# A change to a kernel

A Trainium2 kernel in raw Bass. Each change is traced through the code before it is run; then its result is given, and at the end why.

## The inputs

From the reference program:

~~~python
D_MODEL = 1024
BATCH = 1
SEQ = 1024
DEPTH = 2
DEC_BATCH = 8
DEC_SEQ = 1
PAST_LEN = 4096
PAGE_SIZE = 128
N_MIXERS = 2
N_CONV_LAYERS = (DEPTH + 1) // 2
N_ATTN_LAYERS = DEPTH // 2
CONV_WIDTH = 3
N_HEADS = 8
QK_NOPE_DIM = 128
QK_ROPE_DIM = 64
V_HEAD_DIM = 128
Q_LORA_RANK = 384
KV_LORA_RANK = 256
D_FF = 2816
ROPE_THETA = 10000.0
RMS_EPS = 1e-6
Q_BLOCK = 128
N_MOD = 6
ATTN_SCALE = (QK_NOPE_DIM + QK_ROPE_DIM) ** -0.5
kernel_name = 'hybrid_shortconv_mla_convffn_step'
~~~

The reference program's inputs, by name, type and shape:

~~~text
x_prompt: float32 [1, 1024, 1024]
x_sample: float32 [8, 1, 1024]
cache_kv_latent: float32 [1, 320, 128, 256]
cache_k_rope: float32 [1, 320, 128, 64]
state_mixconv: float32 [1, 8, 2, 1024]
state_ffnconv: float32 [2, 8, 2, 2816]
page_table: int32 [8, 32]
c_prompt: float32 [1, 1024]
c_sample: float32 [8, 1024]
mod_w: float32 [2, 1024, 6144]
mod_b: float32 [2, 6144]
norm_mix_pre: float32 [2, 1024]
norm_mix_post: float32 [2, 1024]
norm_ffn_pre: float32 [2, 1024]
norm_ffn_post: float32 [2, 1024]
sc_w_in: float32 [1, 1024, 3072]
sc_conv_w: float32 [1, 3, 1024]
sc_w_out: float32 [1, 1024, 1024]
mla_w_qa: float32 [1, 1024, 384]
mla_qa_norm: float32 [1, 384]
mla_w_qb: float32 [1, 384, 1536]
mla_w_kva: float32 [1, 1024, 320]
mla_kv_norm: float32 [1, 256]
mla_w_kvb: float32 [1, 256, 2048]
mla_w_o: float32 [1, 1024, 1024]
ffn_w_in: float32 [2, 1024, 5632]
ffn_conv_w: float32 [2, 3, 2816]
ffn_conv_b: float32 [2, 2816]
ffn_w_out: float32 [2, 2816, 1024]
~~~

## The kernel

This version passes the check below. Parts that the changes do not touch are left out, as marked.

~~~python
from contextlib import ExitStack, contextmanager
import numpy as np
import concourse.bass as bass
from concourse import mybir
F32 = mybir.dt.float32
F32R = mybir.dt.float32r
BF16 = mybir.dt.bfloat16
I32 = mybir.dt.int32
ALU = mybir.AluOpType
ACT = mybir.ActivationFunctionType
AX = mybir.AxisListType
P = 128
D = 1024
KD = D // P
TP = 1024
NS = 8
T = TP + NS
KT_TOK = TP // P
F = 2816
KF = F // P
UC, NU = T // 3, 3
PL = TP - (NU - 1) * UC
RB = UC // 4
H = 8
DN, DR, DV = 128, 64, 128
# ... lines 26 to 30 left out
EPS = 1e-6
SCALE = float(DN + DR) ** -0.5
NEG = -1e30
# ... lines 34 to 40 stand in the diff
    def __init__(self, slot, done, before, kt, loads):
        self.slot, self.done, self.before, self.kt, self.loads = slot, done, before, kt, loads
def block_plan():
    last, loads = [0] * 9, [0] * 9
    blocks, first = [], {}
    def add(stage, slots, kts, dmas=None):
        first[stage] = len(blocks)
        for n, (s, kt) in enumerate(zip(slots, kts)):
            loads[s] += 16 * (dmas[n] if dmas else 1)
            blocks.append(Block(s, len(blocks) + 1, last[s], kt, loads[s]))
            last[s] = len(blocks)
    resident = [5, 6, 7, 8, 0, 1, 2, 3]
    after = [4, 5] + [n % 5 for n in range(2 * KF - 2 + NU * KD * len(PARTS22))]
# ... lines 54 to 63 left out
class Tally:
    def __init__(self, n=0):
        self.n, self.loops = n, []
    def __call__(self, more=0):
        value = self.n + more
        for i, per in self.loops:
            value = i * per + value
        return value
    def add(self, k=1):
        self.n += k
def wait(eng, sem, value):
    if isinstance(value, int) and value <= 0:
        return
    eng.wait_ge(sem, value)
@contextmanager
def loop(eng, trips, per):
    entry = {t: t.n for t in per}
    with eng.Fori(0, trips) as i:
        for t, k in per.items():
            t.loops.append((i, k))
        yield i
    for t, k in per.items():
        assert t.n - entry[t] == k, (t.n - entry[t], k)
        t.n += (trips - 1) * k
        t.loops.pop()
def build(nc, ins, outs):
# ... lines 90 to 98 left out
        at = room[0]
# ... lines 100 to 102 left out
    def at(name, shape, off, dt=F32):
        assert name not in names
        names.add(name)
        return nc.alloc_sbuf_tensor_at(name, shape, dt, offset=off, align_bytes=8)
    T4, U4 = T * 4, UC * 4
    WB = KD * P * 4
    A_H = arena(2 * KD * T4)
    A_U = arena(38528)
    A_W = arena(4 * 2 * WB)
    A_A = arena(2 * KF * U4)
    A_C = arena(11136)
    A_S = arena(2752)
    assert room[0] <= nc.sbuf_usable_end, (room[0], nc.sbuf_usable_end)
    A_M, A_MW, A_MA = A_U, A_U + KD * T4, A_U + KD * T4 + 9 * WB
    xT = at("xT", [P, KD, T], A_U)
# ... lines 118 to 133 left out
    off = A_U + 2 * KD * U4 + 2 * WB
# ... lines 135 to 138 left out
    def small(name, shape, dt=F32):
        n = int(np.prod(shape[1:])) * (2 if dt == BF16 else 4)
        off = c0[0]
        c0[0] += (n + 31) // 32 * 32
        assert c0[0] <= A_S, name
        return at(name, shape, off, dt)
    modv = small("modv", [P, 2 * MODS * KD, MLANES])
    vec = small("vec", [P, 4, P])
    ident = small("ident", [P, P])
# ... lines 148 to 150 left out
    prev_mix = small("prev_mix", [P, KD, NS])
    prev_ffn = small("prev_ffn", [P, 2, KF, NS])
    sqx = [small("sqx0", [P, UC]), at("sqx1", [P, UC], A_S)]
    ss_x = at("ss_x", [P, UC], A_S + U4)
    tmp_s = small("tmp_s", [P, KD, NS])
    root_t = small("root_t", [P, 3, 4 * NU])
# ... lines 157 to 187 stand in the diff
    qn_hi = at("qn_hi", [P, KQ, T], A_M + KQ * T4, F32R)
    sqm = [at(f"sqm{i}", [P, T], A_M + (2 * KQ + i) * T4) for i in range(2)]
    kvbV = at("kvbV", [P, KC, H, DV], A_M + 2 * KQ * T4)
    kno = at("kno", [P, H, TP], A_M)
    v_sb = at("v_sb", [P, H, KT_TOK, DV], A_H)
    qno = at("qno", [P, H, T], A_H + KT_TOK * D * 4)
    assert KT_TOK * D * 4 + H * T4 <= 2 * KD * T4
    wn_hi = at("wn_hi", [P, KQ, H, DN], A_MW, F32R)
    off = slots_at[1]
# ... lines 197 to 203 left out
    off = A_MW
# ... lines 205 to 216 left out
    off = A_A + KQ * H * (DN + DR) * 4
    assert A_A - A_MA + KQ * H * (DN + DR) * 4 + 3 * T4 <= H * T4
    rsm = at("rsm", [P, T], off)
    off = A_MA
# ... lines 221 to 230 left out
    off = A_S
# ... lines 232 to 250 left out
    off = A_MW + KC * KTB + KTB // 2
# ... lines 252 to 255 left out
    off = kT_at[1] + KC * KTB + KTB // 2
# ... lines 257 to 263 left out
    off = (off + 31) // 32 * 32
# ... lines 265 to 267 left out
    with ExitStack() as ctx:
        ps = ctx.enter_context(nc.psum_tensor("ps", [P, 8, 512], F32))
        def bank(b):
            return ps[:, b, :]
        def upset(s):
            return ps[:, 3 * s:3 * s + NU, 0:UC]
        rs, stat_b = ps[:, 2, 0:UC], ps[0:RB, 2, UC:UC + 4]
        def chunked(ap):
            return ap.rearrange("p (c n) -> p c n", c=NU)
        def sem(name):
# ... lines 278 to 289 stand in the diff
        a_e, mul_done, conv_done, act_done = sem("a_e"), sem("mul_done"), sem("conv_done"), sem("act_done")
        g_ready, g_out = sem("g_ready"), [sem("g_out0"), sem("g_out1")]
# ... lines 292 to 295 left out
        so_added, sx_ready, sx_added = sem("so_added"), sem("sx_ready"), sem("sx_added")
        stat_ready, var_ready, root_ready = sem("stat_ready"), sem("var_ready"), sem("root_ready")
        inv_ready, rs_ready, invm_ready, rsm_ready = sem("inv_ready"), sem("rs_ready"), sem("invm_ready"), sem("rsm_ready")
        xc_in, t_done, x_new, x_out = sem("xc_in"), sem("t_done"), sem("x_new"), sem("x_out")
        u_ready, hh_ready, h_ready = sem("u_ready"), sem("hh_ready"), sem("h_ready")
# ... lines 301 to 341 left out
        def up_cols(c):
            return slice(c * UC, (c + 1) * UC)
        def ring(j):
            return bank(3 + j % 5)
        def kt_part(m, j):
# ... lines 347 to 352 stand in the diff
        AL0 = {"so": 0, "d0": 2, "op": 8, "d1": 11}
        def parts_of(d):
# ... lines 355 to 407 left out
        def _(sp):
            def load(n, src):
                k = blocks[n]
                wait(sp, w_done, k.before)
# ... lines 412 to 419 stand in the diff
            vrows(0, 123, kv_norm.rearrange("l (m p) -> (l m) p", p=P))
            for n, v in enumerate((n_mix_pre, n_mix_post, n_ffn_pre, n_ffn_post)):
                vrows(1, 16 * n, v.rearrange("l (m p) -> (l m) p", p=P))
            vrows(1, 64, ffn_conv_b.rearrange("l (m p) -> (l m) p", p=P))
            for l in range(2):
# ... lines 425 to 441 stand in the diff
                if d % 2 == 0:
                    for m in range(KD):
                        load(n + m, src[:, :, m * P:(m + 1) * P])
# ... lines 445 to 450 left out
            def load_ffn(l):
                n = first[f"f{l}"]
                for f in range(KF):
# ... lines 454 to 456 left out
            for f in range(KD):
# ... lines 458 to 466 stand in the diff
            for m in range(KC):
                load(n1 + m, block_cols(w_kva, m * P))
            src = w_kva.rearrange("(k p) m -> p k m", p=P)
            k = blocks[n1 + 2]
            wait(sp, w_done, k.before)
# ... lines 472 to 475 left out
            sp.wait_ge(h_ready, 3 * NU)
            sp.dma_start(wq_raw[:].rearrange("p k h n -> p k (h n)"), w_qb.rearrange("(k p) m -> p k m", p=P)
                         ).then_inc(wq_in, 16)
            for g in range(2):
                sp.dma_start(tabC[g * DR:(g + 1) * DR, :], rope_tab[0:DR, :]).then_inc(tab_in, 16)
                sp.dma_start(tabS[g * DR:g * DR + DR // 2, :], rope_tab[DR + DR // 2:P, :]).then_inc(tab_in, 16)
                sp.dma_start(tabS[g * DR + DR // 2:(g + 1) * DR, :], rope_tab[DR:DR + DR // 2, :]).then_inc(tab_in, 16)
# ... lines 483 to 485 left out
            sp.wait_ge(qn_r, NU)
# ... lines 487 to 508 left out
        def _(pool):
# ... lines 510 to 554 left out
            def down_moves(d):
# ... lines 556 to 566 left out
                pool.wait_ge(h_ready, NU * (d + 1) + 1)
# ... lines 568 to 572 left out
                store_x(d, 1)
# ... lines 574 to 580 stand in the diff
            load_act(0, 0)
            load_act(0, 1)
            store_tail(D, mix_p, mix_s[:, 1, :], 2)
# ... lines 584 to 637 left out
            for c in range(NU):
                for t0, n in y_tiles(c):
                    pool.wait_ge(yt_ea, yt + 1)
                    pool.wait_ge(yt_ed, yt + 1)
                    dst = y_sample if t0 == PL and c == NU - 1 else y_prompt[c * UC + t0:c * UC + t0 + n, :]
# ... lines 643 to 653 left out
            pool.wait_ge(state_out, 16 * 3)
# ... lines 655 to 657 left out
        def _(act):
            split = [0]
            def hi_to(n):
                while split[0] <= min(n, len(blocks) - 1):
                    k = blocks[split[0]]
                    act.wait_ge(raw_ready[k.slot], k.loads)
                    act.activation(w_hi[k.slot][:, 0:k.kt, :], w_raw[k.slot][:, 0:k.kt, :], ACT.Copy
                                   ).then_inc(hi_ready, 1)
                    split[0] += 1
# ... lines 667 to 692 stand in the diff
            def square_x(j, m, src, tiles):
                wait(act, x_new, KD * j + m + 1 - KD * NU if j >= NU else 0)
                wait(act, sx_added, 7 * j + max(1, m - 2) if m >= 2 else 7 * j - 1 + m)
                act.activation(tiles[m % 2][:], src[:, m, :], ACT.Square).then_inc(sx_ready, 1)
            def h_round(j, m, u, b):
                c = j % NU
                act.wait_ge(u_ready, KD * j + m + 1)
                if m == 0 and c == NU - 1:
                    act.activation(h_hi[:, :, TP:T], u[:, :, PL:UC], ACT.Copy)
                n = UC if c < NU - 1 else PL
                act.activation(h_hi[:, m, c * UC:c * UC + n], u[:, m, 0:n], ACT.Identity, bias=b[:, m, 0:1]
# ... lines 704 to 717 stand in the diff
                v, n = o_ready(d, c, m)
                act.wait_ge(v, n)
                i = KD * c + m
                if i == 0 and d != 2:
                    stage = ("sc", "f0", None, "f1")[d]
                    act.wait_ge(tail_out, 32 * (d + 1 if d < 2 else 3))
                    for u in range(2):
                        act.wait_ge(g_out[u], 8 * (UP0[stage] + (KF if d else KD)))
# ... lines 726 to 728 left out
                wait(act, so_added, k + max(1, m - 2) if m >= 2 else k - 1 + m)
# ... lines 730 to 732 left out
            def act_hi_group(d, i):
                c, k0, k1 = groups_of(d)[i]
                g = AL0[DOWN[d]] + i
                hi, _, raw = act_at(d, c, k0, k1)
# ... lines 737 to 740 left out
            def down8(d):
# ... lines 742 to 744 left out
                B = mod(l, 3)
# ... lines 746 to 790 left out
            def down22(d):
# ... lines 792 to 795 left out
                B = mod(1, 0)
# ... lines 797 to 842 left out
            def gate_hi(stage, f, dst):
                act.wait_ge(g_ready, UP0[stage] + f + 1)
                act.activation(dst[:, f, :], g_sb[f % 2][:, 0:UC], ACT.Copy).then_inc(gh_ready, 1)
            def conv_in(stage, f, n, parity):
                k = blocks[n]
                act.wait_ge(w_done, k.done)
                wait(act, conv_done, UP0[stage] + f)
                act.activation(chunked(a_sb[:, 2:2 + T]), upset(parity), ACT.Copy).then_inc(a_e, 1)
            hi_to(2)
            for f in range(KD):
                b = first["sc"] + 3 * f
                hi_to(b + 4)
                if f == 0:
# ... lines 856 to 863 stand in the diff
                act.preload_act_table(ACT.Silu)
                stage, n0 = f"f{l}", first[f"f{l}"]
                for f in range(KF):
                    b = n0 + 2 * f
                    hi_to(b + 3)
# ... lines 869 to 878 left out
            def square_root_m(n, k):
                act.wait_ge(varm_ready, n)
                act.activation(t_root[:, 0:k], t_var[:, 0:k], ACT.Sqrt).then_inc(rootm_ready, 1)
# ... lines 882 to 937 left out
            def vk_out(j, dst):
                act.wait_ge(vk_mm, j + 1)
                src = ring(j) if len(dst.shape) == 2 else ring(j).rearrange("p (h n) -> p h n", n=DV)
# ... lines 941 to 1022 left out
            act.activation(ovs[:], bank(0)[:, 0:H * NS].rearrange("p (h b) -> p h b", h=H), ACT.Copy).then_inc(ov_e, 1)
# ... lines 1024 to 1027 left out
        def _(dve):
            steps = Tally()
            split = [0]
            def step(ins):
                ins.then_inc(dve_step, 1)
                steps.add()
            def settle():
                dve.wait_ge(dve_step, steps())
            def lo_to(n):
                while split[0] <= min(n, len(blocks) - 1):
                    k = blocks[split[0]]
                    dve.wait_ge(hi_ready, k.done)
                    dve.tensor_tensor(w_lo[k.slot][:, 0:k.kt, :], w_raw[k.slot][:, 0:k.kt, :],
                                      w_hi[k.slot][:, 0:k.kt, :].bitcast(F32), ALU.subtract
                                      ).then_inc(w_ready, 1)
# ... lines 1043 to 1090 stand in the diff
                step(dve.tensor_tensor(w, dst, v, ALU.mult))
# ... lines 1092 to 1098 stand in the diff
                dve.wait_ge(root_ready, q)
                newton(4, inv_ready)
            def rs_in(q):
                dve.wait_ge(rs_ready, q)
            def add_squares(n, m, dst, tiles, sem_):
                wait(dve, sem_, n + m - 1)
                dve.tensor_tensor(dst[:], (tiles[0] if m == 1 else dst)[:], tiles[m % 2][:], ALU.add).then_inc(sem_, 1)
            def add_x(j, m, tiles):
                dve.wait_ge(sx_ready, KD * j + m + 1)
                add_squares(7 * j, m, ss_x, tiles, sx_added)
            def add_o(d, c, m):
# ... lines 1110 to 1128 stand in the diff
            def h_low(j, u, B, ms):
                c = j % NU
                n = UC if c < NU - 1 else PL
                for m in ms:
# ... lines 1133 to 1138 left out
                    if m == KD - 1:
                        ins.then_inc(h_ready, 1)
# ... lines 1141 to 1149 left out
            def scale_tiles(d, c, G, ms):
                n = UC if c < NU - 1 else PL
                t = 24 * d + KD * c
                for m in ms:
                    dve.scalar_tensor_tensor(o_sb[:, m, 0:n], o_sb[:, m, 0:n], G[:, m, 0:1], rs[:, 0:n],
                                             ALU.mult, ALU.mult).then_inc(t_done, 1)
                dve.wait_ge(xc_in, 16 * (NU * d + c + 1))
# ... lines 1157 to 1169 stand in the diff
            def act_lo_group(d, i):
                c, k0, k1 = groups_of(d)[i]
# ... lines 1172 to 1178 left out
            def down8(d, kt, t0):
                b, l, j0 = first[DOWN[d]], d // 2, NU * (d + 1)
                G, A, B = mod(l, 2), mod(l, 4), mod(l, 3)
# ... lines 1182 to 1236 left out
            def down22(d, t0):
# ... lines 1238 to 1240 left out
                G, A, B = mod(l, 5), mod(1, 1), mod(1, 0)
# ... lines 1242 to 1315 left out
            def gate(stage, f, n, parity):
                k = blocks[n]
                dve.wait_ge(w_done, k.done)
                wait(dve, g_out[f % 2], 8 * UP0[stage] + 16 * (f // 2))
                dve.tensor_tensor(chunked(g_sb[f % 2][:]), chunked(y_sb[:]), upset(parity), ALU.mult).then_inc(g_ready, 1)
# ... lines 1321 to 1324 left out
            def conv_start(h):
                dve.wait_ge(h_ready, h)
# ... lines 1327 to 1331 left out
            for f in range(KD):
                b = first["sc"] + 3 * f
                if f:
                    gate("sc", f - 1, b - 1, 1 - f % 2)
# ... lines 1336 to 1341 stand in the diff
                dve.tensor_tensor(chunked(a_sb[:, 2:2 + T]), chunked(a_sb[:, 2:2 + T]), upset(1 - f % 2), ALU.mult
                                  ).then_inc(mul_done, 1)
                lo_to(b + 5)
# ... lines 1345 to 1350 stand in the diff
            dve.sem_inc(tail_ready, 1)
            gate_low("sc", KD - 1, act8_hi, act8_lo)
            down8(0, KD, 0)
            def up(l):
                stage, n0 = f"f{l}", first[f"f{l}"]
                conv_start(NU * (2 * l + 2))
                for f in range(KF):
                    b = n0 + 2 * f
                    if f:
                        dve.wait_ge(act_done, l * KF + f)
# ... lines 1361 to 1367 left out
                dve.wait_ge(act_done, l * KF + KF)
                gate(stage, KF - 1, first[f"d{l}"] - 1, 1)
                dve.wait_ge(g_ready, UP0[stage] + KF)
# ... lines 1371 to 1542 left out
            dve.sem_inc(cmb_dve, 1)
# ... lines 1544 to 1549 left out
            dve.sem_inc(cmb_dve, 1)
# ... lines 1551 to 1557 left out
        def _(pe):
# ... lines 1559 to 1626 stand in the diff
                                    skip_group_check=True)
                return ins
            def spread(out, k0):
                for t in range(4):
# ... lines 1631 to 1636 stand in the diff
                token_sums(stat_b, ss_x).then_inc(stat_ready, 1)
            def stat_o(q, d, c):
                pe.wait_ge(so_added, 7 * (NU * d + c + 1))
                wait(pe, var_ready, q - 1)
                token_sums(stat_b, ss_o).then_inc(stat_ready, 1)
            def spread_x(q, d, c):
                pe.wait_ge(inv_ready, q)
                pe.wait_ge(t_done, 24 * d + KD * (c + 1))
                spread(rs, 0).then_inc(rs_ready, 1)
            def spread_o(q, d, c):
                pe.wait_ge(inv_ready, q)
                if d < 3 or c == 0:
                    pe.wait_ge(u_ready, KD * (NU * (d + 1) + c))
                else:
                    pe.wait_ge(t_done, 24 * d + KD * c)
# ... lines 1652 to 1662 stand in the diff
                    pe.matmul(o, w_hi[k.slot][:, t, :], h_hi[:, t, up_cols(c)], start=t == 0, stop=False)
                    pe.matmul(o, w_hi[k.slot][:, t, :], h_lo[:, t, up_cols(c)], start=False, stop=False)
                    ins = pe.matmul(o, w_lo[k.slot][:, t, :], h_hi[:, t, up_cols(c)], start=False, stop=t == KD - 1)
# ... lines 1666 to 1675 left out
            def out_tile(d, c, m, between):
# ... lines 1677 to 1681 left out
                for n, (k0, k1) in enumerate(parts):
# ... lines 1683 to 1691 left out
                    hi, lo, _ = act_at(d, c, k0, k1)
# ... lines 1693 to 1747 left out
            def ahead(d, a, v):
                h = NU * (d + 1)
                pe.wait_ge(h_ready, h + 2)
                wait(pe, o_e, 24 * d + 16 + 4)
# ... lines 1752 to 1757 left out
                pe.wait_ge(h_ready, h + 3)
# ... lines 1759 to 1761 left out
            for c in range(NU):
# ... lines 1763 to 1778 stand in the diff
                ahead(2 * l, b, b + 1)
                for f in range(1, KF):
# ... lines 1781 to 1790 left out
            def spread_m(n):
# ... lines 1792 to 1795 left out
                else:
                    pe.wait_ge(lat_r, 1)
                    wait(pe, qn_t, n - 3)
# ... lines 1799 to 1913 left out
            def scores(n):
# ... lines 1915 to 1922 left out
                for b in range(i // 4 + 1):
# ... lines 1924 to 1926 left out
                    if b == i // 4:
                        pe.matmul(out[:, k1 - P:k1], ident_b[:], mask_b[:], start=False, stop=False,
                                  skip_group_check=True)
# ... lines 1930 to 1977 left out
            def decode_scores(m):
# ... lines 1979 to 1984 left out
                for k in range(KC):
                    for g in range(4):
                        pe.matmul(rows(g), qlat[:, k, b, :], kT[z][k][:, g * 512:(g + 1) * 512], start=k == 0, stop=False,
                                  skip_group_check=True)
# ... lines 1989 to 2036 left out
            for k in range(KC):
                o = bank(3)[:, k * NS * H:(k + 1) * NS * H]
                pe.matmul(o, lat_row[:, k * P:(k + 1) * P], e_diag[:].rearrange("p b h -> p (b h)"), start=True, stop=False,
                          skip_group_check=True)
# ... lines 2041 to 2063 left out
def rope_table():
    half = DR // 2
# ... lines 2066 to 2070 left out
def kernel(**inputs):
# ... lines 2072 to 2074 left out
    arrays, ins, outs = {}, [], []
    for name in _INS:
# ... lines 2077 to 2082 left out
        ins.append(nc.dram_tensor(f"in_{name}", a.shape, mybir.dt.from_np(a.dtype), kind="ExternalInput").ap())
    arrays["in_rope"] = rope_table()
    ins.append(nc.dram_tensor("in_rope", (P, T), F32, kind="ExternalInput").ap())
    for name, shape in _OUTS:
        outs.append(nc.dram_tensor(f"out_{name}", shape, F32, kind="ExternalOutput").ap())
# ... lines 2088 to 2090 left out
~~~

## The check

Each version is built for the chip and then run in the instruction-level simulator with its race detector on. The run must end, and the outputs must be finite and agree with the reference within bounds. A version can fail by a data race, a semaphore race, a deadlock, NaN or inf, wrong values, a read of memory that it has not written, or a refusal by the build. The simulator fills memory that was never written with NaN and refuses most reads of bytes that still belong to an earlier tile.

## Change 1, to the kernel above

~~~diff
--- before.py
+++ after.py
@@ -34,7 +34,8 @@
 TAIL = 2 + NS
 MODS = 6
 MLANES = 1 + NS
-MB = 512
+MH = 3 * D
+MG = MH // 8
 PARTS8 = [(0, 8)]
 PARTS22 = [(0, 8), (8, 16), (16, 22)]
 class Block:
@@ -157,31 +158,35 @@
     t_var, t_root, t_inv = root_t[0:RB, 0, :], root_t[0:RB, 1, :], root_t[0:RB, 2, :]
     rows16 = small("rows16", [P, 2 * NS], I32)
     part8 = small("part8", [P, 1], I32)
+    csT = small("csT", [P, KD, MLANES])
     VA, VB = vec[:, 0, :], vec[:, 1, :]
     v_modb, v_scw, v_qan, v_kvn = VA[:, 0:96], VA[:, 96:120], VA[:, 120:123], VA[:, 123:125]
     v_norm = VB[:, 0:64]
     v_cb = VB[:, 64:108]
     x_in = at("x_in", [P, KT_TOK, D], A_H)
-    mod_raw = [at(f"mod_raw{b}", [P, KD, MB], A_H + KT_TOK * D * 4 + b * KD * MB * 4) for b in range(2)]
-    off = A_A
+    mod_raw = [at(f"mod_raw{b}", [P, MH], o + i * MH * 4)
+               for b, (o, i) in enumerate(((A_W, 0), (A_W, 1), (A_H + KT_TOK * D * 4, 0), (A_H + KT_TOK * D * 4, 1)))]
+    mod_late = [at(f"mod_late{b}", [P, MH], A_A + 2 * KD * U4 + b * MH * 4) for b in range(3)]
+    u8 = at("u8", [P, KD, UC], A_A)
+    sqs = [at(f"sqs{i}", [P, UC], A_A + KD * U4 + i * U4) for i in range(2)]
+    off = A_A + KD * U4 + 2 * U4
+    mrow = [at("mrow0", [P, 2, MG], off)]; off += 2 * MG * 4
     xs_in = at("xs_in", [NS, D], off); off += D * 4
     c_in = at("c_in", [MLANES, D], off); off += D * 4
     packs = at("packs", [P, 4, P], off); off += 4 * P * 4
     mix_in = at("mix_in", [2 * NS, D], off); off += D * 4
     ffn_in = at("ffn_in", [2 * NS, 2, F], off); off += 2 * F * 4
     csil = at("csil", [MLANES, D], off); off += D * 4
-    csT = at("csT", [P, KD, MLANES], off); off += 512
     ptmp = at("ptmp", [P, KF, NS], off); off += 1024
-    mrow = [at(f"mrow{i}", [MLANES, MB], off + i * MB * 4) for i in range(2)]; off += 2 * MB * 4
     assert off <= A_A + 2 * KF * U4
-    u8 = at("u8", [P, KD, UC], A_A)
-    sqs = [at(f"sqs{i}", [P, UC], A_A + KD * U4 + i * U4) for i in range(2)]
     off = A_U
     a_sb = at("a_sb", [P, 2 + T], off); off += (2 + T) * 4 + 24
     y_sb = at("y_sb", [P, T], off); off += T4
     g_sb = [at(f"g_sb{i}", [P, T], off + i * T4) for i in range(2)]; off += 2 * T4
     tail = at("tail", [P, KF, TAIL], off); off += KF * TAIL * 4 + 16
     tail_t = at("tail_t", [TAIL, F], A_U)
+    off = (off + 31) // 32 * 32
+    mrow.append(at("mrow1", [P, 2, MG], off)); off += 2 * MG * 4
     assert off <= slots_at[4] and F * 4 <= 3 * T4
     q_raw = at("q_raw", [P, KQ, T], A_M)
     qn_lo = at("qn_lo", [P, KQ, T], A_M, F32R)
@@ -278,12 +283,12 @@
             return ctx.enter_context(nc.semaphore(name))
         const_ready = sem("const_ready")
         vec_in, c_loaded, mix_loaded, ffn_loaded = sem("vec_in"), sem("c_loaded"), sem("mix_loaded"), sem("ffn_loaded")
-        x_loaded, xs_loaded, state_out = sem("x_loaded"), sem("xs_loaded"), sem("state_out")
+        x_loaded, xs_loaded, state_out = [sem("x_loaded0"), sem("x_loaded1")], sem("xs_loaded"), sem("state_out")
         csil_ready = sem("csil_ready")
         setup_t, setup_e = sem("setup_t"), sem("setup_e")
-        xt_t, xt_e = sem("xt_t"), sem("xt_e")
-        mod_loaded = [sem("mod_loaded0"), sem("mod_loaded1")]
-        mod_mm, mrow_e = sem("mod_mm"), sem("mrow_e")
+        xt_t, xt_ea, xt_ed = sem("xt_t"), sem("xt_ea"), sem("xt_ed")
+        mod_loaded = [sem(f"mod_loaded{b}") for b in range(4)]
+        mod_mm, mod_ea, mod_ed = sem("mod_mm"), sem("mod_ea"), sem("mod_ed")
         mod_t, mod_done = sem("mod_t"), sem("mod_done")
         raw_ready = [sem(f"raw_ready{i}") for i in range(9)]
         hi_ready, w_ready, w_done = sem("hi_ready"), sem("w_ready"), sem("w_done")
@@ -347,6 +352,21 @@
             if j < 8:
                 return kT[m % 2][j // 4][:, (j % 4) * 512:(j % 4 + 1) * 512]
             return kTr[m % 2][:, (j - 8) * 512:(j - 7) * 512]
+        def mod_tile(j):
+            if j < KD:
+                return mod_raw[j % 4], j % 4, 16 * (j // 4 + 1)
+            b = (j - KD) % 3
+            return mod_late[b], b, 32 + 16 * ((j - KD) // 3 + 1)
+        def mod_src(j):
+            h, k = j // KD, j % KD
+            return mod_w[h // 2][k * P:(k + 1) * P, h % 2 * MH:(h % 2 + 1) * MH]
+        MOD_STEPS = {p: (KD + 2 * i, KD + 2 * i + 1) for i, p in enumerate((1, 2, 3, 4, 6, 7, 8, 9, 11, 12, 13, 14))}
+        MOD_PART = {j: p for p, js in MOD_STEPS.items() for j in js}
+        MOD_TURN = {5: 1, 10: 2, 15: 3}
+        def modg(h, b):
+            return modv[:, h * 24 + 12 * b:h * 24 + 12 * (b + 1), :].rearrange("p (g i) c -> p i g c", g=4)
+        def modb(h, b):
+            return v_modb[:, h * 24 + 12 * b:h * 24 + 12 * (b + 1)].rearrange("p (g i) -> p i g", g=4)
         blocks, first = block_plan()
         UP0 = {"sc": 0, "f0": KD, "f1": KD + KF}
         DOWN = ["so", "d0", "op", "d1"]
@@ -412,8 +432,24 @@
                 sp.dma_start(w_raw[k.slot][:, 0:k.kt, :], src).then_inc(raw_ready[k.slot], 16)
             def vrows(t, r0, src):
                 sp.dma_start(packs[r0:r0 + src.shape[0], t, :], src).then_inc(vec_in, 16)
+            def load_mod(j):
+                dst, b, _ = mod_tile(j)
+                if KD <= j < KD + 3:
+                    sp.wait_ge(setup_e, 3)
+                    sp.wait_ge(mod_mm, KD)
+                if j >= KD + 3:
+                    sp.wait_ge(mod_mm, j - 2)
+                elif 4 <= j < KD:
+                    sp.wait_ge(mod_mm, j - 3)
+                sp.dma_start(dst[:], mod_src(j)).then_inc(mod_loaded[b], 16)
             sp.dma_start(c_in[0:1, :], c_prompt).then_inc(c_loaded, 16)
             sp.dma_start(c_in[1:MLANES, :], c_sample).then_inc(c_loaded, 16)
+            for z in range(2):
+                sp.dma_start(x_in[:, 4 * z:4 * z + 4, :], x_prompt[512 * z:512 * z + 512, :].rearrange("(t p) d -> p t d", p=P)
+                             ).then_inc(x_loaded[z], 16)
+            sp.dma_start(xs_in[:], x_sample).then_inc(xs_loaded, 16)
+            for j in range(4):
+                load_mod(j)
             vrows(0, 0, mod_b.rearrange("l (m p) -> (l m) p", p=P))
             vrows(0, 96, sc_conv_w.rearrange("k (m p) -> (k m) p", p=P))
             vrows(0, 120, qa_norm.rearrange("l (m p) -> (l m) p", p=P))
@@ -425,17 +461,9 @@
                 vrows(2 + l, 0, ffn_conv_w[l].rearrange("k (m p) -> (k m) p", p=P))
             sp.dma_start(mix_in[:], state_mix.rearrange("b k d -> (b k) d")).then_inc(mix_loaded, 16)
             sp.dma_start(ffn_in[:], state_ffn.rearrange("l b k d -> (b k) l d")).then_inc(ffn_loaded, 16)
-            sp.dma_start(x_in[:], x_prompt.rearrange("(t p) d -> p t d", p=P)).then_inc(x_loaded, 16)
-            sp.dma_start(xs_in[:], x_sample).then_inc(xs_loaded, 16)
-            mods = Tally(1)
-            for l in range(2):
-                with loop(sp, MODS, {mods: 2}) as i:
-                    for b in range(2):
-                        c = sp.snap(i * (2 * MB) + b * MB)
-                        sp.wait_ge(mod_mm, mods())
-                        mods.add()
-                        sp.dma_start(mod_raw[b][:], mod_w[l][:, bass.ds(c, MB)].rearrange("(k p) m -> p k m", p=P)
-                                     ).then_inc(mod_loaded[b], 16)
+            for j in range(4, KD):
+                load_mod(j)
+            sp.wait_ge(mod_mm, 6)
             def load_down(d, w):
                 src = w.rearrange("(k p) m -> p k m", p=P)
                 n = first[DOWN[d]]
@@ -458,9 +486,15 @@
                 for u, c in enumerate((D, 2 * D, 0)):
                     n = 3 * f + u
                     if n == 4:
+                        for j in range(KD, KD + 3):
+                            load_mod(j)
                         sp.wait_ge(h_ready, NU)
                         sp.wait_ge(x_saved, 16 * NU)
                     load(n, block_cols(sc_w_in, c + f * P))
+                    for j in range(KD + 3, 4 * KD):
+                        if MOD_PART[j - 3] + 5 == n:
+                            load_mod(j)
+            sp.wait_ge(mod_mm, 4 * KD)
             load_down(0, sc_w_out)
             load_ffn(0)
             n1 = first["m1"]
@@ -574,7 +608,8 @@
                 pool.wait_ge(h_ready, NU * (d + 1) + 2)
                 load_x(d, 2)
                 store_x(d, 2)
-            pool.wait_ge(xt_e, 2 * (KT_TOK + 1))
+            pool.wait_ge(xt_ea, KT_TOK + 1)
+            pool.wait_ge(xt_ed, KT_TOK + 1)
             for c in range(NU):
                 pool.dma_start(x_d[c], xT[:, :, up_cols(c)]).then_inc(x_saved, 16)
             store_g("sc", KD)
@@ -667,26 +702,14 @@
             act.preload_act_table(ACT.Silu)
             act.wait_ge(c_loaded, 32)
             act.activation(csil[:], c_in[:], ACT.Silu).then_inc(csil_ready, 1)
-            n = 0
             for t in range(KT_TOK + 1):
                 w = P if t < KT_TOK else NS
-                for half in range(2):
-                    act.wait_ge(xt_t, n + 1)
-                    act.activation(xT[:, 4 * half:4 * half + 4, t * P:t * P + w],
-                                   bank(5 + n % 3).rearrange("p (k t) -> p k t", k=4)[:, :, 0:w], ACT.Copy
-                                   ).then_inc(xt_e, 1)
-                    n += 1
-            mms, turned = Tally(2), Tally(-2)
-            def mod_evac():
-                for b in range(2):
-                    act.wait_ge(mod_mm, mms(1))
-                    wait(act, mod_t, turned(1))
-                    mms.add()
-                    turned.add()
-                    act.activation(mrow[b][:], bank(b)[0:MLANES, :], ACT.Copy).then_inc(mrow_e, 1)
-            mod_evac()
-            with loop(act, 2 * MODS - 1, {mms: 2, turned: 2}):
-                mod_evac()
+                act.wait_ge(xt_t, 2 * t + 1)
+                act.activation(xT[:, 0:4, t * P:t * P + w], bank(3 + 2 * t % 3).rearrange("p (k t) -> p k t", k=4)[:, :, 0:w],
+                               ACT.Copy).then_inc(xt_ea, 1)
+            def mod_evac(h):
+                act.wait_ge(mod_mm, KD * (h + 1))
+                act.activation(mrow[h > 0][:, 0, :], bank(6)[:, 0:MG], ACT.Copy).then_inc(mod_ea, 1)
             def root(q):
                 act.wait_ge(var_ready, q)
                 act.activation(t_root[:, 0:4], t_var[:, 0:4], ACT.Sqrt).then_inc(root_ready, 1)
@@ -704,14 +727,17 @@
                                ).then_inc(hh_ready, 1)
             def mod(l, kind):
                 return modv[:, (l * MODS + kind) * KD:(l * MODS + kind + 1) * KD, :]
-            act.wait_ge(xt_e, 2 * (KT_TOK + 1))
             act.preload_act_table(ACT.Sqrt)
+            act.wait_ge(xt_ea, KT_TOK + 1)
+            act.wait_ge(xt_ed, KT_TOK + 1)
             for c in range(NU):
                 for m in range(KD):
                     square_x(c, m, xT[:, :, up_cols(c)], sqs)
-                root(c + 1)
-                if c == 0:
-                    hi_to(1)
+            act.wait_ge(var_ready, NU)
+            act.activation(t_root, t_var, ACT.Sqrt).then_inc(root_ready, NU)
+            mod_evac(0)
+            hi_to(1)
+            for c in range(NU):
                 for m in range(KD):
                     h_round(c, m, u8, mod(0, 0))
             def out_tile(d, c, m):
@@ -856,8 +882,14 @@
                     act.wait_ge(x_saved, 16 * NU)
                 else:
                     gate_hi("sc", f - 1, act8_hi)
+                if f == 5:
+                    mod_evac(3)
                 conv_in("sc", f, b, f % 2)
+                if f == 3:
+                    mod_evac(2)
                 hi_to(b + 5)
+                if f == 1:
+                    mod_evac(1)
             gate_hi("sc", KD - 1, act8_hi)
             down8(0)
             def up(l):
@@ -1043,48 +1075,53 @@
                     split[0] += 1
             dve.wait_ge(rows_ready, 1)
             dve.tensor_scalar(part8[:], part8[:], 4, None, ALU.arith_shift_right).then_inc(rows_ready, 1)
+            step(dve.memset(ps[:, 6:8, :], 0.0))
+            settle()
+            dve.sem_inc(setup_e, 1)
             dve.wait_ge(setup_t, 1)
-            for t, r in enumerate((125, 108, 66, 66)):
-                step(dve.tensor_copy(vec[:, t, 0:r], bank(0)[:, t * P:t * P + r]))
-            dve.wait_ge(setup_t, 2)
             dve.tensor_copy(csT[:], bank(1)[:, 0:KD * MLANES].rearrange("p (k c) -> p k c", k=KD)).then_inc(setup_e, 1)
-            settle()
-            def taps(b, kt, w, dst):
-                state = bank(b)[:, 0:kt * 2 * NS].rearrange("p (m b k) -> p m b k", m=kt, b=NS)
+            for t in range(KT_TOK + 1):
+                w = P if t < KT_TOK else NS
+                dve.wait_ge(xt_t, 2 * t + 2)
+                dve.tensor_copy(xT[:, 4:8, t * P:t * P + w],
+                                bank(3 + (2 * t + 1) % 3).rearrange("p (k t) -> p k t", k=4)[:, :, 0:w]).then_inc(xt_ed, 1)
+            def taps(src, kt, w, dst):
+                state = src.rearrange("p (m b k) -> p m b k", m=kt, b=NS)
                 for k, out in ((0, dst), (1, ptmp[:, 0:kt, :])):
                     step(dve.tensor_tensor(out, state[:, :, :, k],
                                            w[:, k * kt:(k + 1) * kt].unsqueeze(2).to_broadcast([P, kt, NS]), ALU.mult))
                 settle()
                 step(dve.tensor_tensor(dst, dst, ptmp[:, 0:kt, :], ALU.add))
                 settle()
-            dve.wait_ge(setup_t, 3)
-            taps(2, KD, v_scw, prev_mix[:])
-            for l in range(2):
-                dve.wait_ge(setup_t, 4 + l)
-                taps(3 + l, KF, vec[:, 2 + l, :], prev_ffn[:, l])
-            dve.sem_inc(setup_e, 1)
-            mods = Tally()
-            with loop(dve, MODS, {mods: 4}) as i:
-                for b in range(4):
-                    mods.add()
-                    dve.wait_ge(mod_t, mods())
-                    m0 = i * 16 + 4 * b
-                    dve.tensor_tensor(modv[:, bass.ds(m0, 4), :],
-                                      bank(2 + b % 2)[:, 0:4 * MLANES].rearrange("p (m c) -> p m c", m=4),
-                                      v_modb[:, bass.ds(m0, 4)].unsqueeze(2).to_broadcast([P, 4, MLANES]),
-                                      ALU.add).then_inc(mod_done, 1)
-            dve.wait_ge(mod_done, 4 * MODS)
+            def vectors_in():
+                dve.wait_ge(setup_t, 2)
+                for t, r in enumerate((125, 108, 66, 66)):
+                    step(dve.tensor_copy(vec[:, t, 0:r], bank(0)[:, t * P:t * P + r]))
+                settle()
+                dve.wait_ge(setup_t, 5)
+                taps(bank(2)[:, 0:2 * NS * KD], KD, v_scw, prev_mix[:])
+                for l, src in enumerate((bank(2)[:, P:P + 2 * NS * KF], bank(1)[:, P:P + 2 * NS * KF])):
+                    taps(src, KF, vec[:, 2 + l, :], prev_ffn[:, l])
+                dve.sem_inc(setup_e, 1)
             def mod(l, kind):
                 return modv[:, (l * MODS + kind) * KD:(l * MODS + kind + 1) * KD, :]
             def gain(n, l):
                 return v_norm[:, (2 * n + l) * KD:(2 * n + l + 1) * KD].unsqueeze(2).to_broadcast([P, KD, MLANES])
-            for l in range(2):
-                for s in range(2):
-                    step(dve.scalar_tensor_tensor(mod(l, 3 * s + 1), mod(l, 3 * s + 1), 1.0, gain(2 * s, l),
-                                                  ALU.add, ALU.mult))
-                    step(dve.tensor_tensor(mod(l, 3 * s + 2), mod(l, 3 * s + 2), gain(2 * s + 1, l), ALU.mult))
-            settle()
-            def newton(k, sem_):
+            def mod_evac(h):
+                dve.wait_ge(mod_mm, KD * (h + 1))
+                dve.tensor_copy(mrow[h > 0][:, 1, :], bank(7)[:, 0:MG]).then_inc(mod_ed, 1)
+            def mod_finish(h):
+                l, s = h // 2, h % 2
+                dve.wait_ge(mod_t, h + 1)
+                for b in range(2):
+                    dve.tensor_tensor(modg(h, b), bank(6 + b)[:, 0:MG].rearrange("p (i g w) -> p i g w", g=4, w=32)[:, :, :, 0:MLANES],
+                                      modb(h, b).unsqueeze(3).to_broadcast([P, 3, 4, MLANES]), ALU.add).then_inc(mod_done, 1)
+                dve.wait_ge(mod_done, 2 * (h + 1))
+                step(dve.scalar_tensor_tensor(mod(l, 3 * s + 1), mod(l, 3 * s + 1), 1.0, gain(2 * s, l),
+                                              ALU.add, ALU.mult))
+                step(dve.tensor_tensor(mod(l, 3 * s + 2), mod(l, 3 * s + 2), gain(2 * s + 1, l), ALU.mult))
+                settle()
+            def newton(k, sem_, by=1):
                 dst, v, w = t_inv[:, 0:k], t_var[:, 0:k], t_root[:, 0:k]
                 step(dve.reciprocal(dst, w))
                 settle()
@@ -1092,7 +1129,7 @@
                 settle()
                 step(dve.scalar_tensor_tensor(w, w, -0.5, dst, ALU.mult, ALU.mult))
                 settle()
-                dve.scalar_tensor_tensor(dst, w, 1.5, dst, ALU.add, ALU.mult).then_inc(sem_, 1)
+                dve.scalar_tensor_tensor(dst, w, 1.5, dst, ALU.add, ALU.mult).then_inc(sem_, by)
             def inv_root(q):
                 dve.wait_ge(stat_ready, q)
                 dve.tensor_scalar(t_var[:, 0:4], stat_b, 1.0 / D, EPS, ALU.mult, ALU.add).then_inc(var_ready, 1)
@@ -1110,19 +1147,19 @@
                 if m:
                     dve.wait_ge(o_e, 24 * d + KD * c + m + 1)
                     add_squares(7 * (NU * d + c), m, ss_o, sq, so_added)
-            def modulate_s(j, x, u, A, B):
+            def modulate_s(j, x, u, A, B, rs):
                 step(dve.tensor_tensor(tmp_s[:], x[:, :, -NS:], A[:, :, 1:MLANES], ALU.mult))
                 settle()
                 step(dve.tensor_tensor(tmp_s[:], tmp_s[:], rs[:, PL:UC].unsqueeze(1).to_broadcast([P, KD, NS]), ALU.mult))
                 settle()
                 step(dve.tensor_tensor(u[:, :, PL:UC], tmp_s[:], B[:, :, 1:MLANES], ALU.add))
                 settle()
-            def modulate(j, x, u, A, B):
+            def modulate(j, x, u, A, B, rs=rs):
                 c = j % NU
                 n = UC
                 if c == NU - 1:
                     n = PL
-                    modulate_s(j, x, u, A, B)
+                    modulate_s(j, x, u, A, B, rs)
                 for m in range(KD):
                     dve.scalar_tensor_tensor(u[:, m, 0:n], x[:, m, 0:n], A[:, m, 0:1], rs[:, 0:n], ALU.mult, ALU.mult
                                              ).then_inc(u_ready, 1)
@@ -1157,13 +1194,21 @@
                 for m in ms:
                     dve.wait_ge(t_done, t + m + 1)
                     dve.tensor_tensor(xc[:, m, 0:n], xc[:, m, 0:n], o_sb[:, m, 0:n], ALU.add).then_inc(x_new, 1)
-            dve.wait_ge(xt_e, 2 * (KT_TOK + 1))
             for c in range(NU):
+                wait(dve, stat_ready, c)
                 for m in range(1, KD):
                     add_x(c, m, sqs)
-                inv_root(c + 1)
+            dve.wait_ge(stat_ready, NU)
+            dve.tensor_scalar(t_var, ps[0:RB, 2, UC:UC + 4 * NU], 1.0 / D, EPS, ALU.mult, ALU.add).then_inc(var_ready, NU)
+            dve.wait_ge(root_ready, NU)
+            newton(4 * NU, inv_ready, NU)
+            vectors_in()
+            mod_evac(0)
+            mod_finish(0)
+            for c in range(NU):
                 rs_in(c + 1)
-                modulate(c, xT[:, :, up_cols(c)], u8, mod(0, 1), mod(0, 0))
+                wait(dve, h_ready, c)
+                modulate(c, xT[:, :, up_cols(c)], u8, mod(0, 1), mod(0, 0), bank((2, 5, 2)[c])[:, 0:UC])
                 if c == 0:
                     lo_to(1)
                 h_low(c, u8, mod(0, 0), range(KD))
@@ -1336,6 +1381,12 @@
                 lo_to(b + 4)
                 if f:
                     gate_low("sc", f - 1, act8_hi, act8_lo)
+                if f == 2:
+                    mod_finish(1)
+                if f == 3:
+                    mod_evac(2)
+                if f == 5:
+                    mod_evac(3)
                 dve.wait_ge(a_e, f + 1)
                 k = blocks[b + 1]
                 dve.wait_ge(w_done, k.done)
@@ -1345,6 +1396,12 @@
                 dve.wait_ge(mul_done, f + 1)
                 conv("sc", f, v_scw, KD, prev_mix)
                 dve.wait_ge(conv_done, f + 1)
+                if f == 1:
+                    mod_evac(1)
+                if f == 3:
+                    mod_finish(2)
+                if f == 5:
+                    mod_finish(3)
             gate("sc", KD - 1, first["so"] - 1, (KD - 1) % 2)
             dve.wait_ge(g_ready, KD)
             settle()
@@ -1559,68 +1616,36 @@
             def trans(out, in_):
                 r = in_.shape[0]
                 return pe.transpose(out, in_, ident[0:r, 0:r])
-            pe.sem_inc(mod_mm, 2)
-            pe.wait_ge(const_ready, 5)
-            pe.wait_ge(vec_in, 16 * 11)
-            for t, r in enumerate((125, 108, 66, 66)):
-                ins = trans(bank(0)[:, t * P:t * P + r], packs[0:r, t, :])
-            ins.then_inc(setup_t, 1)
-            pe.wait_ge(csil_ready, 1)
-            for k in range(KD):
-                ins = trans(bank(1)[:, k * MLANES:(k + 1) * MLANES], csil[:, k * P:(k + 1) * P])
-            ins.then_inc(setup_t, 1)
-            pe.wait_ge(mix_loaded, 16)
-            for k in range(KD):
-                ins = trans(bank(2)[:, k * 2 * NS:(k + 1) * 2 * NS], mix_in[:, k * P:(k + 1) * P])
-            ins.then_inc(setup_t, 1)
-            pe.wait_ge(ffn_loaded, 16)
-            for l in range(2):
-                for k in range(KF):
-                    ins = trans(bank(3 + l)[:, k * 2 * NS:(k + 1) * 2 * NS], ffn_in[:, l, k * P:(k + 1) * P])
-                ins.then_inc(setup_t, 1)
-            pe.wait_ge(x_loaded, 16)
-            pe.wait_ge(xs_loaded, 16)
-            for n in range(2 * (KT_TOK + 1)):
-                t, half = n // 2, n % 2
-                wait(pe, xt_e, n - 2)
-                for k in range(4):
-                    c = (4 * half + k) * P
-                    src = x_in[:, t, c:c + P] if t < KT_TOK else xs_in[:, c:c + P]
-                    w = P if t < KT_TOK else NS
-                    ins = trans(bank(5 + n % 3)[:, k * P:k * P + w], src)
-                ins.then_inc(xt_t, 1)
-            pe.wait_ge(setup_e, 2)
-            mods, evacs, turns = [Tally(), Tally()], Tally(), Tally()
-            def mod_product(b):
-                mods[b].add(16)
-                pe.wait_ge(mod_loaded[b], mods[b]())
-                wait(pe, mrow_e, evacs(-1))
-                evacs.add()
-                for k in range(KD):
-                    ins = pe.matmul(bank(b)[0:MLANES, :], csT[:, k, :], mod_raw[b][:, k, :],
-                                    start=k == 0, stop=k == KD - 1)
+            def mod_product(j):
+                src, b, n = mod_tile(j)
+                h, k = j // KD, j % KD
+                pe.wait_ge(mod_loaded[b], n)
+                if k == 0:
+                    wait(pe, mod_done, 2 * h)
+                for g in range(8):
+                    ins = pe.matmul(bank(6 + g // 4)[32 * (g % 4):32 * (g % 4) + MLANES, 0:MG], csT[:, k, :],
+                                    src[:, g * MG:(g + 1) * MG], start=k == 0, stop=k == KD - 1, skip_group_check=True)
                 ins.then_inc(mod_mm, 1)
-            def mod_turn(b):
-                pe.wait_ge(mrow_e, turns(1))
-                wait(pe, mod_done, turns(-1))
-                turns.add()
-                for m in range(4):
-                    ins = pe.matmul(bank(2 + b)[:, m * MLANES:(m + 1) * MLANES], mrow[b][:, m * P:(m + 1) * P],
-                                    ident[0:MLANES, 0:MLANES], start=True, stop=True)
+            def mod_turn(h):
+                pe.wait_ge(mod_ea, h + 1)
+                pe.wait_ge(mod_ed, h + 1)
+                for b in range(2):
+                    for i in range(3):
+                        ins = trans(bank(6 + b)[:, i * P:(i + 1) * P], mrow[h > 0][:, b, i * P:(i + 1) * P])
                 ins.then_inc(mod_t, 1)
-            mod_product(0)
-            mod_product(1)
-            mod_turn(0)
-            mod_product(0)
-            mod_turn(1)
-            mod_product(1)
-            mod_turn(0)
-            with loop(pe, 2 * MODS - 2, {mods[0]: 16, mods[1]: 16, evacs: 2, turns: 2}):
-                mod_product(0)
-                mod_turn(1)
-                mod_product(1)
-                mod_turn(0)
-            mod_turn(1)
+            def mods_after(p):
+                for j in MOD_STEPS.get(p, ()):
+                    mod_product(j)
+                if p in MOD_TURN:
+                    mod_turn(MOD_TURN[p])
+            def first_stat(c):
+                pe.wait_ge(sx_added, 7 * (c + 1))
+                token_sums(ps[0:RB, 2, UC + 4 * c:UC + 4 * c + 4], ss_x).then_inc(stat_ready, 1)
+            def first_spread(c):
+                pe.wait_ge(inv_ready, NU)
+                if c == 2:
+                    pe.wait_ge(u_ready, KD)
+                spread(bank((2, 5, 2)[c])[:, 0:UC], 4 * c).then_inc(rs_ready, 1)
             def token_sums(out, src):
                 for t in range(src.shape[1] // RB):
                     ins = pe.matmul(out[:, t:t + 1], src[:, t * RB:(t + 1) * RB], ones[:, 0:1], start=True, stop=True,
@@ -1631,6 +1656,55 @@
                     ins = pe.matmul(out[:, t * RB:(t + 1) * RB], t_inv[:, k0 + t:k0 + t + 1].to_broadcast([RB, P]),
                                     ident[0:RB, 0:RB], start=True, stop=True, skip_group_check=True)
                 return ins
+            pe.wait_ge(const_ready, 5)
+            pe.wait_ge(csil_ready, 1)
+            for k in range(KD):
+                ins = trans(bank(1)[:, k * MLANES:(k + 1) * MLANES], csil[:, k * P:(k + 1) * P])
+            ins.then_inc(setup_t, 1)
+            for n in range(2 * (KT_TOK + 1)):
+                t, half = n // 2, n % 2
+                if n in (0, 8):
+                    pe.wait_ge(x_loaded[n // 8], 16)
+                if n == 2 * KT_TOK:
+                    pe.wait_ge(xs_loaded, 16)
+                if n >= 3:
+                    pe.wait_ge((xt_ea, xt_ed)[(n - 3) % 2], (n - 3) // 2 + 1)
+                for k in range(4):
+                    c = (4 * half + k) * P
+                    src = x_in[:, t, c:c + P] if t < KT_TOK else xs_in[:, c:c + P]
+                    w = P if t < KT_TOK else NS
+                    ins = trans(bank(3 + n % 3)[:, k * P:k * P + w], src)
+                ins.then_inc(xt_t, 1)
+            pe.wait_ge(setup_e, 2)
+            mod_product(0)
+            first_stat(0)
+            mod_product(1)
+            mod_product(2)
+            first_stat(1)
+            mod_product(3)
+            first_stat(2)
+            pe.wait_ge(vec_in, 16 * 11)
+            for t, r in enumerate((125, 108, 66, 66)):
+                ins = trans(bank(0)[:, t * P:t * P + r], packs[0:r, t, :])
+            ins.then_inc(setup_t, 1)
+            mod_product(4)
+            mod_product(5)
+            pe.wait_ge(var_ready, NU)
+            pe.wait_ge(mix_loaded, 16)
+            for k in range(KD):
+                ins = trans(bank(2)[:, k * 2 * NS:(k + 1) * 2 * NS], mix_in[:, k * P:(k + 1) * P])
+            ins.then_inc(setup_t, 1)
+            pe.wait_ge(ffn_loaded, 16)
+            for l in range(2):
+                for k in range(KF):
+                    ins = trans(bank(2 - l)[:, P + k * 2 * NS:P + (k + 1) * 2 * NS], ffn_in[:, l, k * P:(k + 1) * P])
+                ins.then_inc(setup_t, 1)
+            mod_product(6)
+            mod_product(7)
+            mod_turn(0)
+            pe.wait_ge(setup_e, 3)
+            for c in range(NU):
+                first_spread(c)
             def stat_x(q, j):
                 pe.wait_ge(sx_added, 7 * (j + 1))
                 wait(pe, var_ready, q - 1)
@@ -1652,11 +1726,6 @@
                 spread(rs, 0).then_inc(rs_ready, 1)
             def q_post(d, c):
                 return NU + 6 * d + (2 * c if d < 3 else c) + 1
-            for c in range(NU):
-                stat_x(c + 1, c)
-                pe.wait_ge(inv_ready, c + 1)
-                wait(pe, u_ready, KD * c)
-                spread(rs, 0).then_inc(rs_ready, 1)
             def product(n, o, c, between=None):
                 k = blocks[n]
                 for t in range(KD):
@@ -1763,16 +1832,21 @@
                 pe.wait_ge(h_ready, c + 1)
                 up_part(b, 0, [c])
                 up_part(b + 1, 1, [c])
+            mods_after(1)
             pe.wait_ge(a_e, 1)
             up_part(b + 2, 0, range(NU))
+            mods_after(2)
             for f in range(1, KD):
                 p, n = f % 2, b + 3 * f
                 pe.wait_ge(mul_done, f)
                 up_part(n, p, range(NU))
+                mods_after(3 * f)
                 pe.wait_ge(g_ready, f)
                 up_part(n + 1, 1 - p, range(NU))
+                mods_after(3 * f + 1)
                 pe.wait_ge(a_e, f + 1)
                 up_part(n + 2, p, range(NU))
+                mods_after(3 * f + 2)
             down(0, KD, 1, 0)
             def ffn(l):
                 b, u0 = first[f"f{l}"], UP0[f"f{l}"]
~~~

### Trace

1. Diff in order.
   - MB becomes MH = 3072 and MG = 384.
   - csT moves to the small area. `mod_raw` is four [P, 3072] tiles, `mod_late` three more, mrow0 is in A_A and mrow1 in A_U.
   - x_loaded splits by half, xt_e splits by engine, and mod_loaded has four entries. mod_ea and mod_ed are new.
   - Helpers map the 32 weight tiles j (h = j//8, k = j%8).
   - SP reorders its loads and interleaves `load_mod`. Pool waits on both xt semaphores.
   - ACT and DVE share the xT evacuation. The statistics of three chunks are batched. `mod_evac`/`mod_finish` enter the sc loop.
   - PE accumulates the modulation in banks 6 and 7.

2. Space. U4 = 1376. In A_A: u8 0..11008, sqs ..13760, mrow0 ..16832, xs_in ..20928, c_in ..25024, packs ..27072, mix_in ..31168, ffn_in ..53696, csil ..57792, ptmp ..58816. The limit is 60544. mod_late spans 22016..58880. mod_raw 0 and 1 take 24576 of A_W's 32768. The other two end at 57344 of A_H's 66048. mrow1 is at A_U+17440..20512, and `slots_at[4]` is defined in unprinted lines. The small area holds 9856 named bytes with csT, against 11136. Three left-out lines share the other 1280, so that total cannot be formed.

3. Do late tiles overwrite setup inputs? Loads 8..10 wait `setup_e` 3 and `mod_mm` 8. The increments are: memset settled (1), csT (2), taps settled (3). The value 3 needs all of them, so packs, mix_in, ffn_in, csil and ptmp are finished. act8_hi and act8_lo are two KD*UC tiles (22016 bytes), which would end where mod_late begins if they start at A_A. Their declarations are unprinted. `load_down(0)` waits mod_mm 32.

4. Do blocks 0..3 overwrite mod_raw in A_W? Tiles 0 and 1 are read by j = 0, 4 and 1, 5. `sp.wait_ge(mod_mm, 6)` comes first, which is enough. Tiles 2 and 3 share memory with A_H, where h presumably lives. h is written after rs_ready, and PE issues the spreads after products 6 and 7. The Trainium skill states that matmuls complete in program order. Closed.

5. mod_loaded values. Buffer 0: j=0 is 16, j=4 is 32, j=8 is 48, j=11 is 64. Load j≥11 waits mod_mm j-2, meaning product j-3 is done, and that product used the same late buffer. One load per semaphore is in flight. Closed.

6. Transposes into xT. n uses bank 3+n%3. n=3 waits xt_ea 1 for n=0, n=4 waits xt_ed 1, and n=17 waits (14)%2=0, xt_ea 8. ACT reads `3 + 2 * t % 3`, that is 3+(2t)%3, matching n=2t. ACT squares wait for 9 on both; DVE reads xT only after sx_ready and later.

7. Batched statistics. `first_stat(c)` writes bank 2 columns 344+4c. DVE waits stat_ready c before rewriting ss_x. root_t has 12 columns. var, root and inv rise by 3, which keeps the q numbering. Is an increment of 3 on an engine instruction refused? The Trainium skill lists compute semaphores as rising by 1. The earlier code had only `sem_inc` by 2, and DMAs by 16. Nothing printed shows a refusal; a small risk stays. mix and ffn transposes into bank 2 wait var_ready 3, after the statistics are read.

8. Spreads use banks 2, 5, 2. The first waits setup_e 3, so the taps have left bank 2. The third waits u_ready 8, when chunk 0's modulate has finished reading. up_part c=2 writes banks 2 and 5 only after h_ready 3. u8 reuse waits h_ready c, and h_low follows ACT's hh_ready.

9. Banks 6 and 7. Eight groups of M=9 start at partitions 0, 32, 64, 96 in two banks, 384 columns each. Each k=0 carries start. By the Trainium skill the clear covers bank × written quadrant, so the four groups stay separate. Could the full 128-partition evacuation read unwritten rows? `memset(ps[:, 6:8, :], 0.0)` is settled before setup_e 1, and PE needs 2. Later rounds find finite transpose results there, and lanes 9..31 are discarded by `[:, :, :, 0:MLANES]`. Is PE held off the reads? Turn waits mod_ea and mod_ed; product k=0 waits mod_done 2h. In the evacuation ACT reads only bank 6, DVE only bank 7. The sc products use banks 0..5.

10. Index mapping. Weight column g*384+i*128+p gives channel tile 3g+i. For bank b this is 12b+3g'+i, as in `(g i)`. The transpose output column is i*128+32g'+lane, as in `(i g w)`. The bias index h*24 equals l*48+24s. Three free dims fit the three 3-D patterns. Kinds 3s..3s+2 are covered before mod_finish scales them.

11. Hang in the sc loop? Product j sits at part p(j), its load after block p(j-3)+5, which waits for block p(j-3). j=11,12 come at n=6; j=13,14 at n=7; j=15,16 at n=8; j=31 at n=18.
    - Turn 1 (p=5): the ACT and DVE evacuations at f=1 need mod_mm 16 (p=4) and block 8, loadable after block 3. Product 16 at p=6 waits mod_done 4; DVE at f=2 needs gate block 5 and lo_to(10), loadable after block 5. No cycle.
    - Turn 2 (p=10): mod_mm 24 comes at p=9; product 23 is loaded at n=13 after block 8. DVE evacuates before waiting for a_e 4; ACT after conv_in, which needs block 9 and conv_done 3. Product 24 at p=11 waits mod_finish(2). DVE gets there through a_e 4, block 10 and lo_to(14), with load 14 after block 9. No cycle.
    - Turn 3 (p=15): mod_mm 32 is reached at p=14; gate 4 needs block 14. Clear.

12. mrow1 lies under xT. Do the x_d stores still read it? ACT waits `x_saved` at f=0 before conv_in. DVE's write at f=1 follows a_e 2, so it is ordered too. Rewriting mrow1 at h=2 waits mod_mm 24, issued behind turn 1 on PE. mrow0 is read by turn 0 before act8_lo exists.

13. Does modulate_s's new sixth argument have all callers? The one printed call passes it; calls in left-out lines cannot be judged.

14. The riskiest new access is the full-partition evacuation and reuse of banks 6 and 7, closed by the settled memset and `wait(pe, mod_done, 2 * h)`. Residual risks are the small-area total and build rules on increments. The forecast is that the version should pass.

Verdict before the run: it passes the check (chance of passing: 79 in 100).

### Result

The version passed the check. It also gave the right result on a Trainium2 chip.

## Why change 1 passed

A near version failed with a data race:

~~~text
RaceCondition: Single-core race (core 0)
WRITE(u8_115) without proper synchronization with prior op READ(u8_115) which is DVE instruction #67, but this WRITE is only synchronized with DVE instructions through #64.
Prior Instruction I-4434 : DVE TensorScalarPtr wait:S[hh_ready]>=1 out=[dt.float32r@h_lo_51_set:[[8256, 128], [1, 344]]] in=[dt.float32@u8_115_set:[[2752, 128], [1, 344]], dt.float32@modv_91_set:[[864, 128], [1, 1]], dt.float32@h_hi_50_set:[[8256, 128], [1, 344]]] op0=AluOpType.add reverse0=False op1=AluOpType.subtract reverse1=False apply_transpose=False is_tensor_scalar_addr=False is_scalar_tensor_tensor=True is_tensor_tensor_scan=False negate_second_output=False 
[cut]
~~~

From that version to this one:

~~~diff
--- before.py
+++ after.py
@@ -1208,4 +1208,5 @@
             for c in range(NU):
                 rs_in(c + 1)
+                wait(dve, h_ready, c)
                 modulate(c, xT[:, :, up_cols(c)], u8, mod(0, 1), mod(0, 0), bank((2, 5, 2)[c])[:, 0:UC])
                 if c == 0:
~~~

The easiest break is the reuse of the single `u8` buffer over three chunks. In the old kernel each chunk ran `inv_root(c + 1)` between `h_low` of one chunk and `modulate` of the next. Its `newton` steps settle on `dve_step`, and `rs_ready` then came from a spread that waited for that chunk's `inv_ready`. Those waits on later DVE work covered the earlier `h_low` reads.

Change 1 runs one `newton(4 * NU, inv_ready, NU)` before the loop. `first_spread(1)` waits only for `inv_ready` 3, so `rs_in(2)` can pass without showing that chunk 0's `h_low` has finished. The near version's message names that reader: DVE #67, output `h_lo`, wait `hh_ready` >= 1, input `u8` of 344 columns. The racing WRITE is likely chunk 1's `modulate`; the message does not print it.

`wait(dve, h_ready, c)` closes it, because the last tile of each `h_low` raises `h_ready`. ACT's reads of `u8` are covered too, since `h_low` follows `hh_ready`.

The rule drawn from the message: a DVE write needs a wait or an explicit drain covering an earlier DVE access to the same bytes. The VectorE skill page says DRAIN does not make a same-engine read-after-write safe. It does not measure this write-after-read, and no chip run of the near version is shown.

The trace in hindsight. The forecast was right. Step 8 decided it: "u8 reuse waits h_ready c, and h_low follows ACT's hh_ready" is the ordering the near version lacked, though the step gives it half a sentence and step 14 ranks banks 6 and 7 as riskier. Steps 2, 3, 11 and 13 lean partly on left-out lines: `slots_at[4]` and the rest of the small area, the `act8_hi` declarations, the slot order of the blocks, and the other `modulate` calls. The pass settles that the layout builds and that an engine increment of 3 on `var_ready`, `root_ready` and `inv_ready` is accepted.

To carry over. When per-chunk work with its own waits is hoisted out of a loop that reuses one buffer, check which of those waits had ordered the next chunk's write after the last chunk's reads, on the same engine too.
